# A change to a kernel

A Trainium2 kernel in Tile for eight cores. Each change is traced through the code before it is run; then its result is given, and at the end why.

## The inputs

From the reference program:

~~~python
D_MODEL = 1024
BATCH = 1
SEQ = 1024
DEPTH = 2
GRID_W = 64
CTX_LEN = 256
HEAD_DIM = 64
N_Q_HEADS = 16
N_KV_HEADS = 4
Q_PER_KV = N_Q_HEADS // N_KV_HEADS
D_ATTN = N_Q_HEADS * HEAD_DIM
D_KV = N_KV_HEADS * HEAD_DIM
D_LRU = D_MODEL
LRU_BLOCKS = 16
LRU_BLOCK = D_LRU // LRU_BLOCKS
CONV_W = 4
CONV_PAD_LEFT = 2
LRU_C = 8.0
ROPE_THETA = 10000.0
Q_BLOCK = 128
EPS = 1e-6
D_IN = 2 * D_ATTN + 2 * D_KV + 2 * D_LRU + 2 * D_MODEL
kernel_name = "hybrid_gqa_rglru_dit_trunk"
_drawn_inputs = setup_float32
def setup_float32(seed: int = 0) -> dict:
    key = jax.random.key(0)
    ks = jax.random.split(key, 20)
    def nrm(k, shape, s):
        return jax.random.normal(k, shape, jnp.float32) * s
    a0 = jax.random.uniform(ks[14], (DEPTH, 2, D_LRU), jnp.float32, minval=0.9, maxval=0.999)
    return {
        "x": nrm(ks[0], (BATCH, SEQ, D_MODEL), 1.0),
        "c": nrm(ks[1], (BATCH, D_MODEL), 1.0),
        "ctx": nrm(ks[2], (BATCH, CTX_LEN, D_MODEL), 1.0),
        "c_ctx": nrm(ks[3], (D_MODEL,), 1.0),
        "norm_g": 1.0 + nrm(ks[4], (DEPTH, D_MODEL), 0.05),
        "w_mod": nrm(ks[5], (DEPTH, D_MODEL, 3 * D_MODEL), 0.5 * D_MODEL ** -0.5),
        "b_mod": nrm(ks[6], (DEPTH, 3 * D_MODEL), 0.01),
        "w_in": nrm(ks[7], (DEPTH, D_MODEL, D_IN), D_MODEL ** -0.5),
        "q_norm_g": 1.0 + nrm(ks[8], (DEPTH, HEAD_DIM), 0.05),
        "k_norm_g": 1.0 + nrm(ks[9], (DEPTH, HEAD_DIM), 0.05),
        "conv_w": nrm(ks[10], (DEPTH, CONV_W, D_LRU), CONV_W ** -0.5),
        "conv_b": nrm(ks[11], (DEPTH, D_LRU), 0.01),
        "lru_gate_w": nrm(ks[12], (DEPTH, 2, 2, LRU_BLOCKS, LRU_BLOCK, LRU_BLOCK), LRU_BLOCK ** -0.5),
        "lru_gate_b": nrm(ks[13], (DEPTH, 2, 2, D_LRU), 0.01),
        "lru_lambda": jnp.log(a0) - jnp.log1p(-a0),
        "w_a_out": nrm(ks[15], (DEPTH, D_ATTN, D_MODEL), D_ATTN ** -0.5),
        "w_b_out": nrm(ks[16], (DEPTH, D_LRU, D_MODEL), D_LRU ** -0.5),
        "w_out": nrm(ks[17], (DEPTH, D_MODEL, D_MODEL), D_MODEL ** -0.5),
    }
def setup_float32(seed=0):
    import zlib
    import numpy as np
    out = dict(_drawn_inputs(seed))
    spreads = {}
    factors = {'ctx': 6.576,
     'c_ctx': 3.161,
     'norm_g': 3.872,
     'b_mod': 5.01,
     'q_norm_g': 8.0,
     'k_norm_g': 8.0,
     'conv_b': 8.0,
     'lru_gate_b': 8.0}
    for name, (base, spread) in spreads.items():
        noise = np.random.default_rng([zlib.crc32(name.encode()), seed]).standard_normal(out[name].shape)
        drawn = base * np.exp(spread * noise) if base else spread * noise
        out[name] = __import__('jax').numpy.asarray(drawn.astype(out[name].dtype))
    for name, factor in factors.items():
        out[name] = (out[name] * factor).astype(out[name].dtype)
    return out
def setup_inputs():
    return {k: jnp.asarray(v).astype(jnp.bfloat16) for k, v in setup_float32(0).items()}
~~~

## The kernel

This version passes the check below.

~~~python
import numpy as np
import concourse.bass as bass
from concourse import mybir
AF = mybir.ActivationFunctionType
OP = mybir.AluOpType
AX = mybir.AxisListType
F32 = mybir.dt.float32
F16 = mybir.dt.float16
BF = mybir.dt.bfloat16
I32 = mybir.dt.int32
G8 = [list(range(8))]
EPS = 1e-6
def input_shard_spec():
    ax = ("core_a", "core_b", "hbm")
    return {"x": (None, ax, None), "ctx": (None, ax, None)}
def _rope_tables():
    freqs = 10000.0 ** (-np.arange(16, dtype=np.float64) / 16)
    p = np.arange(128)
    tab = np.zeros((128, 8, 2, 32), np.float32)
    for t in range(8):
        rows = 2 * t + p // 64
        cols = p % 64
        ang = np.concatenate([rows[:, None] * freqs, cols[:, None] * freqs], 1)
        tab[:, t, 0] = np.cos(ang)
        tab[:, t, 1] = np.sin(ang)
    return tab.reshape(128, 512)
def kernel(tc, ins, outs):
    nc = tc.nc
    pid = nc.sync.partition_id()
    kvh = pid // 2
    V, S, P, T = nc.vector, nc.scalar, nc.gpsimd, nc.tensor
    def after(inst, dep):
        tc.add_manual_dep(
            inst.ins, dep.ins.name,
            mybir.DependencyInfo(mybir.DependencyClass.Sync, mybir.DependencyReason.DATA),
            reason="keep the exchange ahead of the bulk load",
        )
    id32_d = nc.inline_tensor(np.eye(128, dtype=np.float32), name="id32c")
    rope_d = nc.inline_tensor(_rope_tables(), name="ropec")
    from contextlib import ExitStack
    from itertools import islice
    with ExitStack() as st:
        sb = st.enter_context(tc.sbuf_pool(name="sb", bufs=1))
        sb3 = st.enter_context(tc.sbuf_pool(name="sb3", bufs=3))
        sb2 = st.enter_context(tc.sbuf_pool(name="sb2", bufs=2))
        ps_1 = st.enter_context(tc.psum_pool(name="ps_1", bufs=3))
        ps_2 = st.enter_context(tc.psum_pool(name="ps_2", bufs=2))
        ps_p = st.enter_context(tc.psum_pool(name="ps_p", bufs=3))
        ps_t = ps_1
        sbp = st.enter_context(tc.sbuf_pool(name="sbp", bufs=6))
        def wv(*streams):
            live = [[g, n, 0] for g, n in streams]
            while live:
                x = min(live, key=lambda e: (e[2] + 0.5) / e[1])
                x[2] += 1
                if next(x[0], x) is x:
                    live.remove(x)
                else:
                    yield
        def weave(*streams):
            for _ in wv(*streams):
                pass
        def pj():
            return ps_p.tile([128, 512], F32, name="pj", tag="pj")
        def s1t():
            return ps_1.tile([128, 512], F32, name="s1", tag="s1")
        def s2t():
            return ps_2.tile([128, 2, 256], F32, name="s2")
        csl = bass.ds(pid * 128, 128)
        prc = sb.tile([16, 128], BF, name="prc")
        pra = sb.tile([22, 128], BF, name="pra")
        prb = sb.tile([22, 128], BF, name="prb")
        id32 = sb.tile([128, 128], F32, name="id32")
        id16 = sb.tile([128, 128], F16, name="id16")
        idb = sb.tile([128, 128], BF, name="idb")
        xin = sb.tile([128, 1024], BF, name="xin", tag="zaA")
        cin = sb.tile([32, 1024], BF, name="cin", tag="zaB")
        wmod = [sb.tile([128, 8, 3, 128], BF, name=f"wmod{l}", tag="tr" if l == 0 else "a") for l in range(2)]
        rope = sb.tile([128, 8, 2, 32], F32, name="rope")
        gqk = sb.tile([128, 2, 2, 64], F32, name="gqk")
        gqkb = sb.tile([128, 2, 2, 64], BF, name="gqkb")
        def load_wmod(l):
            wm = ins["w_mod"][l].rearrange("(k p) c -> p k c", p=128)
            return [nc.sync.dma_start(out=wmod[l][:, :, t, :], in_=wm[:, :, bass.ds(pid * 128 + t * 1024, 128)]) for t in range(3)]
        warm = sb.tile([128, 1], F32, name="warm")
        V.memset(warm[:], 0.0)
        S.activation(warm[:], warm[:], AF.Tanh)
        nc.scalar.dma_start(out=xin[:], in_=ins["x"][0])
        load_wmod(0)
        nc.scalar.dma_start(out=id32[:], in_=id32_d[:, :])
        nc.scalar.dma_start(out=cin[:], in_=ins["ctx"][0])
        nc.scalar.dma_start(out=prc[0:8, :], in_=ins["c"][0].rearrange("(k p) -> k p", p=128))
        nc.scalar.dma_start(out=prc[8:16, :], in_=ins["c_ctx"].rearrange("(k p) -> k p", p=128))
        nc.sync.dma_start(out=pra[16:22, :], in_=ins["b_mod"].rearrange("l (t c) -> (l t) c", t=3)[:, csl])
        nc.sync.dma_start(out=pra[0:16, :], in_=ins["norm_g"].rearrange("l (k p) -> (l k) p", p=128))
        def load_cols(l, dep1=None, dep2=None):
            wi = ins["w_in"][l].rearrange("(k p) c -> p k c", p=128)
            wt = sb.tile([128, 8, 384], BF, name="wt")
            wu = sb.tile([128, 8, 256], BF, name="wu")
            def ld(dst, src, dep=None):
                i = nc.sync.dma_start(out=dst, in_=src)
                if dep is not None:
                    after(i, dep)
            ld(wt[:, :, 64:128], wi[:, :, bass.ds(kvh * 64 + 1024, 64)])
            ld(wt[:, :, 0:64], wi[:, :, bass.ds(kvh * 64 + 1280, 64)])
            def rest():
                ld(wt[:, :, 128:256], wi[:, :, bass.ds(pid * 128, 128)], dep1)
                ld(wt[:, :, 256:384], wi[:, :, bass.ds(pid * 128 + 1536, 128)], dep1)
            def rest2(dep2):
                ld(wu[:, :, 0:128], wi[:, :, bass.ds(pid * 128 + 2560, 128)], dep2)
                ld(wu[:, :, 128:256], wi[:, :, bass.ds(pid * 128 + 3584, 128)], dep2)
            if dep1 is None:
                rest()
                rest2(None)
            return wt, wu, rest, rest2
        def load_big(l, deps):
            wi = ins["w_in"][l].rearrange("(k p) c -> p k c", p=128)
            ws = []
            for src, dep in zip((wi[:, :, 4608:5632], wi[:, :, 5632:6656],
                        ins["w_b_out"][l].rearrange("(k p) c -> p k c", p=128),
                        ins["w_a_out"][l].rearrange("(k p) c -> p k c", p=128),
                        ins["w_out"][l].rearrange("(k p) c -> p k c", p=128)), deps):
                w = sb3.tile([128, 8, 1024], BF, name="big")
                after(nc.sync.dma_start(out=w[:], in_=src), dep)
                ws.append(w)
            return ws
        cols = load_cols(0, dep1=True)
        nc.sync.dma_start(out=prb[0:8, :], in_=ins["conv_w"].rearrange("l j c -> (l j) c")[:, csl])
        nc.sync.dma_start(out=prb[8:10, :], in_=ins["conv_b"][:, csl])
        nc.sync.dma_start(out=prb[10:18, :], in_=ins["lru_gate_b"].rearrange("l d g c -> (l d g) c")[:, csl])
        nc.sync.dma_start(out=prb[18:22, :], in_=ins["lru_lambda"].rearrange("l d c -> (l d) c")[:, csl])
        nc.sync.dma_start(out=rope[:], in_=rope_d[:, :].rearrange("p (t s f) -> p t s f", t=8, s=2))
        nc.sync.dma_start(out=gqkb[:, 0, :, :], in_=ins["k_norm_g"][:, :].partition_broadcast(128))
        nc.sync.dma_start(out=gqkb[:, 1, :, :], in_=ins["q_norm_g"][:, :].partition_broadcast(128))
        def newton(y, x, shape, tag):
            c = 0.703952253
            t = sb.tile(shape, F32, name=tag)
            V.tensor_scalar(out=t[:].bitcast(I32), in0=x.bitcast(I32), scalar1=1, scalar2=None, op0=OP.arith_shift_right)
            V.tensor_scalar(out=y.bitcast(I32), in0=t[:].bitcast(I32), scalar1=-1.0, scalar2=1595932665.0, op0=OP.mult, op1=OP.add)
            for m, a in ((-1.0, 2.38924456), (-0.5 * c * c * c, 1.5 * c)):
                V.tensor_tensor(out=t[:], in0=y, in1=y, op=OP.mult)
                V.scalar_tensor_tensor(out=t[:], in0=t[:], scalar=m, in1=x, op0=OP.mult, op1=OP.mult)
                V.scalar_tensor_tensor(out=y, in0=t[:], scalar=a, in1=y, op0=OP.add, op1=OP.mult)
        ones = sb.tile([128, 128], BF, name="ones")
        xT = sb.tile([128, 8, 160], F32, name="xT0")
        xsq = sb.tile([128, 8, 160], BF, name="xsq", tag="zsB")
        rb = sb.tile([128, 160], F32, name="rb")
        xv = sb.tile([128, 160], F32, name="xv")
        pa = sb.tile([128, 38], F32, name="pa")
        modall = [sb.tile([128, 8, 3, 2], F32, name=f"modall{l}") for l in range(2)]
        s4 = sb.tile([128, 8, 2, 2], F16, name="s4")
        Gm, Sh, Gt = [], [], []
        def rsqrt_norm(xsq):
            p = s1t()
            for k in range(8):
                T.matmul(p[:, 0:160], lhsT=ones[:], rhs=xsq[:, k, :], start=k == 0, stop=k == 7)
            V.tensor_scalar(out=xv[:], in0=p[:, 0:160], scalar1=1.0 / 1024, scalar2=EPS, op0=OP.mult, op1=OP.add)
            newton(rb[:], xv[:], [128, 160], "xnt")
        def times_rb(out, x):
            for eng, a, b in ((V, 0, 2), (P, 6, 8), (V, 2, 4), (V, 4, 6)):
                eng.tensor_tensor(out=out[:, a:b, :], in0=x[:, a:b, :], in1=rb[:].unsqueeze(1).to_broadcast([128, b - a, 160]), op=OP.mult)
        def mod_mm(l):
            mp = pj()
            for t in range(3):
                for k in range(8):
                    T.matmul(mp[:, t * 4:t * 4 + 4], lhsT=wmod[l][:, k, t, :], rhs=s4[:, k, :, :], start=k == 0, stop=k == 7)
            ms = sb.tile([128, 3, 2], F32, name=f"ms{l}")
            V.tensor_reduce(out=ms[:], in_=mp[:, 0:12].rearrange("p (t c h) -> p t c h", t=3, c=2), op=OP.add, axis=AX.X)
            V.tensor_tensor(out=ms[:], in0=ms[:], in1=pa[:, 32 + 3 * l:35 + 3 * l].unsqueeze(2).to_broadcast([128, 3, 2]), op=OP.add)
            return ms
        def mod_gather(l, ms):
            with tc.collective(replica_groups=G8, shared_outs=[modall[l][:]], sems=1) as cc:
                inc = cc.remote_dma_broadcast_einops(modall[l][:], ms[:], remote_sem=cc.sems[0], repeat="R p t c -> S p R t c")
                trig = cc.last_trigger
                cc.wait_inc(cc.sems[0], inc, acquire=[modall[l][:]])
            return trig
        def mod_use(l):
            g = sb.tile([128, 8, 2], F32, name=f"gm{l}")
            V.scalar_tensor_tensor(out=g[:], in0=modall[l][:, :, 1, :], scalar=1.0, in1=pa[:, 16 + 8 * l:24 + 8 * l].unsqueeze(2).to_broadcast([128, 8, 2]), op0=OP.add, op1=OP.mult)
            Gm.append(g)
            Sh.append(modall[l][:, :, 0, :])
        def mod_gate(l):
            gt = sb.tile([128, 8, 2], F32, name=f"gt{l}")
            V.tensor_scalar(out=gt[:], in0=modall[l][:, :, 2, :], scalar1=0.25, scalar2=None, op0=OP.mult)
            Gt.append(gt)
        def bc32(ap):
            return ap.unsqueeze(2).to_broadcast([128, 8, 32])
        def send_h(Hown):
            hall = sb.tile([128, 8, 8, 160], F16, name="hall", tag="hall")
            with tc.collective(replica_groups=G8, shared_outs=[hall[:]], sems=1) as cc:
                inc = cc.remote_dma_broadcast_einops(hall[:], Hown[:], remote_sem=cc.sems[0], repeat="R p k f -> S p R k f")
                trig = cc.last_trigger
                cc.wait_inc(cc.sems[0], inc, acquire=[hall[:]])
            return hall, trig
        ET = mybir.EngineType
        order = {ET.PE, ET.DVE, ET.Activation}
        with tc.manual_schedule(engines=order):
            V.memset(ones[:], 1.0)
            V.tensor_copy(idb[:], id32[:])
            xq = [ps_1.tile([128, 1024], BF, name="xq", tag="s1") for _ in range(2)]
            for k in range(8):
                T.transpose(xq[k // 4][:, (k % 4) * 128:(k % 4 + 1) * 128], xin[:, k * 128:(k + 1) * 128], idb[:])
            xqv = [x[:, 0:512].rearrange("p (k f) -> p k f", k=4) for x in xq]
            S.activation(xsq[:, 0:4, 0:128], xqv[0], AF.Square)
            V.tensor_copy(xT[:, 4:8, 0:128], xqv[1])
            S.activation(xsq[:, 4:8, 0:128], xqv[1], AF.Square)
            V.tensor_copy(xT[:, 0:4, 0:128], xqv[0])
            cq = ps_1.tile([128, 1024], BF, name="xq", tag="s1")
            for k in range(8):
                T.transpose(cq[:, k * 32:(k + 1) * 32], cin[:, k * 128:(k + 1) * 128], idb[0:32, 0:32])
            cqv = cq[:, 0:256].rearrange("p (k f) -> p k f", k=8)
            S.activation(xsq[:, :, 128:160], cqv, AF.Square)
            V.tensor_copy(xT[:, :, 128:160], cqv)
            pa_ps = ps_t.tile([128, 1024], BF, name="tp", tag="s1")
            T.transpose(pa_ps[:, 0:16], prc[:, :], idb[0:16, 0:16])
            V.tensor_copy(pa[:, 0:16], pa_ps[:, 0:16])
            ct = sb.tile([128, 16], F32, name="ct")
            S.activation(ct[:], pa[:, 0:16], AF.Tanh, scale=0.5)
            cs = sb.tile([128, 16], F32, name="cs")
            V.scalar_tensor_tensor(out=cs[:], in0=ct[:], scalar=1.0, in1=pa[:, 0:16], op0=OP.add, op1=OP.mult)
            V.tensor_scalar(out=cs[:], in0=cs[:], scalar1=0.5, scalar2=None, op0=OP.mult)
            csv = cs[:].rearrange("p (c k) -> p k c", c=2)
            V.tensor_copy(s4[:, :, :, 0], csv)
            V.tensor_tensor(out=s4[:, :, :, 1], in0=csv, in1=s4[:, :, :, 0], op=OP.subtract)
            rsqrt_norm(xsq)
            pa_ps = ps_t.tile([128, 1024], BF, name="tp", tag="s1")
            T.transpose(pa_ps[:, 0:22], pra[:, :], idb[0:22, 0:22])
            V.tensor_copy(pa[:, 16:38], pa_ps[:, 0:22])
            ms0 = mod_mm(0)
            xn = sb.tile([128, 8, 160], F32, name="xn", tag="m1")
            times_rb(xn, xT)
        mtrig = mod_gather(0, ms0)
        with tc.manual_schedule(engines=order):
            mod_use(0)
            h = sb.tile([128, 8, 160], F16, name="hown")
            for k in range(8):
                if k < 5:
                    h_last = V.tensor_scalar(out=h[:, k, 0:128], in0=xn[:, k, 0:128], scalar1=Gm[0][:, k, 0:1], scalar2=Sh[0][:, k, 0:1], op0=OP.mult, op1=OP.add)
                else:
                    S.activation(h[:, k, 0:128], xn[:, k, 0:128], AF.Identity, scale=Gm[0][:, k, 0:1], bias=Sh[0][:, k, 0:1])
            hc_t = sb.tile([128, 8, 32], F32, name="hc_t")
            P.tensor_tensor(out=hc_t[:], in0=xn[:, :, 128:160], in1=bc32(Gm[0][:, :, 1]), op=OP.mult)
            P.tensor_tensor(out=h[:, :, 128:160], in0=hc_t[:], in1=bc32(Sh[0][:, :, 1]), op=OP.add)
        hall, trig = send_h(h)
        V.tensor_copy(id16[:], id32[:])
        mod_gate(0)
        for dst, src in ((cols[0][:, :, 128:256], 0), (cols[0][:, :, 256:384], 1536)):
            after(nc.sync.dma_start(out=dst, in_=ins["w_in"][0].rearrange("(k p) c -> p k c", p=128)[:, :, bass.ds(pid * 128 + src, 128)]), trig)
        cols[3](trig)
        lg = sb.tile([128, 8, 128], BF, name="lg")
        V.memset(lg[:], 0.0)
        for b in range(2):
            after(nc.sync.dma_start(out=lg[b * 64:b * 64 + 64, :, b * 64:b * 64 + 64], in_=ins["lru_gate_w"].rearrange("l d g h i j -> h i (l d g) j")[bass.ds(pid * 2 + b, 1)][0]), trig)
        for i in load_wmod(1):
            after(i, trig)
        big = load_big(0, [trig] * 5)
        after(V.tensor_copy(gqk[:], gqkb[:]), h_last)
        V.tensor_scalar(out=gqk[:, 1, :, :], in0=gqk[:, 1, :, :], scalar1=0.125, scalar2=None, op0=OP.mult)
        def tables(l, eng, eng2):
            A = sb.tile([128, 9, 2, 64], F32, name="tabA")
            B = sb.tile([128, 8, 2, 64], F32, name="tabB")
            ng = sb.tile([128, 2, 64], F32, name="ng")
            eng.tensor_scalar(out=ng[:], in0=gqk[:, :, l, :], scalar1=-1.0, scalar2=0.0, op0=OP.mult, op1=OP.add)
            eng.tensor_copy(A[:, 8, :, :], gqk[:, :, l, :])
            for w in range(2):
                g = gqk[:, w, l, :]
                for hf in range(2):
                    cc_ = rope[:, :, 0, hf * 16:hf * 16 + 16]
                    sn_ = rope[:, :, 1, hf * 16:hf * 16 + 16]
                    for s in range(2):
                        o = hf * 32 + s * 16
                        op_ = hf * 32 + (1 - s) * 16
                        gp = (ng[:, w, :] if s == 0 else g)[:, op_:op_ + 16]
                        eng.tensor_tensor(out=A[:, 0:8, w, o:o + 16], in0=cc_, in1=g[:, o:o + 16].unsqueeze(1).to_broadcast([128, 8, 16]), op=OP.mult)
                        eng2.tensor_tensor(out=B[:, :, w, o:o + 16], in0=sn_, in1=gp.unsqueeze(1).to_broadcast([128, 8, 16]), op=OP.mult)
            return A, B
        tab = tables(0, V, P)
        upad = sb.tile([128, 1286], F16, name="upad")
        for a, b in ((0, 2), (258, 261), (1285, 1286)):
            V.memset(upad[:, a:b], 0.0)
        V.memset(upad[:, 772:773], 0.0)
        vaug = sb.tile([128, 10, 65], F16, name="vaug")
        V.memset(vaug[:, :, 64:65], 1.0)
        kat = sb.tile([128, 10, 128], F16, name="kat")
        V.memset(kat[:, :, 127:128], 1.0)
        pb_ps = ps_t.tile([128, 1024], BF, name="tp", tag="s1")
        T.transpose(pb_ps[:, 0:22], prb[:, :], idb[0:22, 0:22])
        pb = sb.tile([128, 22], F32, name="pb")
        after(V.tensor_copy(pb[:], pb_ps[:, 0:22]), h_last)
        dconv = sb.tile([128, 8, 128], F16, name="dconv")
        for q in range(8):
            P.tensor_scalar(out=dconv[:, q, :], in0=id16[:], scalar1=pb[:, q:q + 1], scalar2=0.0, op0=OP.mult, op1=OP.add)
        lam = pb[:, 18:22]
        spa = sb.tile([128, 4], F32, name="spa")
        spb = sb.tile([128, 4], F32, name="spb")
        spc = sb.tile([128, 3, 4], F32, name="spc")
        S.activation(spa[:], lam, AF.Abs)
        S.activation(spa[:], spa[:], AF.Exp, scale=-1.0)
        S.activation(spa[:], spa[:], AF.Ln, bias=1.0)
        S.activation(warm[:], spa[:, 0:1], AF.Tanh)
        V.tensor_scalar(out=spb[:], in0=lam, scalar1=-1.0, scalar2=0.0, op0=OP.mult, op1=OP.max)
        V.tensor_tensor(out=spa[:], in0=spa[:], in1=spb[:], op=OP.add)
        V.tensor_scalar(out=spc[:, 0, :], in0=spa[:], scalar1=-4.0, scalar2=None, op0=OP.mult)
        V.tensor_scalar(out=spc[:, 1, :], in0=spa[:], scalar1=2.0, scalar2=None, op0=OP.mult)
        hgb = sb.tile([128, 8], F32, name="hgb")
        V.tensor_scalar(out=hgb[:], in0=pb[:, 10:18], scalar1=0.5, scalar2=None, op0=OP.mult)
        for l in range(2):
            last = l == 1
            tabA, tabB = tab
            wt, wu = cols[0], cols[1]
            wgA, wgB, wb, wa, wo = big
            n = 128 if last else 160
            i0 = 2 if last else 0
            hcx = sb.tile([128, 8, 256], F16, name="hcx", tag="w")
            V.tensor_copy(hcx[:].rearrange("p k (r f) -> p k r f", r=8), hall[:, :, :, 128:160].rearrange("p r k f -> p k r f"))
            def htile(i, k):
                return hall[:, i - 2, k, 0:128] if i >= 2 else hcx[:, k, i * 128:(i + 1) * 128]
            def hchunk(cn, k):
                return hcx[:, k, :] if cn == 0 else hall[:, 4 * (cn - 1):4 * cn, k, 0:128]
            ssk = sb.tile([128, 10], F32, name="ssk")
            kr = sb.tile([128, 10, 64], F32, name="kr")
            rvk = sb.tile([128, 10], F32, name="rvk")
            rk = sb.tile([128, 10], F32, name="rk")
            kdT = sb.tile([128, 1280], F16, name="kdT")
            kaT = sb.tile([128, 1280], F16, name="kaT")
            qT = sb.tile([128, 1280], F16, name="qT")
            def tpt():
                return ps_t.tile([128, 1024], F16, name="tp", tag="s1")
            def kvproj(tl):
                nt, i = len(tl), tl[0]
                p = s1t()
                pv = p[:].rearrange("p (t c) -> p t c", c=128)
                for t, ii in enumerate(tl):
                    for k in range(8):
                        T.matmul(pv[:, t, :], lhsT=htile(ii, k), rhs=wt[:, k, 0:128], start=k == 0, stop=k == 7)
                ks = pv[:, 0:nt, 64:128]
                sq = sb2.tile([128, 4, 64], F32, name="sqk")
                S.activation(sq[:, 0:nt, :], ks, AF.Square)
                V.tensor_reduce(out=ssk[:, i:i + nt], in_=sq[:, 0:nt, :], op=OP.add, axis=AX.X)
                V.tensor_scalar(out=rvk[:, i:i + nt], in0=ssk[:, i:i + nt], scalar1=1.0 / 64, scalar2=EPS, op0=OP.mult, op1=OP.add)
                newton(rk[:, i:i + nt], rvk[:, i:i + nt], [128, nt], f"rkt{i}")
                S.copy(vaug[:, i:i + nt, 0:64], pv[:, 0:nt, 0:64])
                if i < 2:
                    V.tensor_tensor(out=kr[:, 0:2, :], in0=ks, in1=tabA[:, 8, 0, :].unsqueeze(1).to_broadcast([128, 2, 64]), op=OP.mult)
                else:
                    t2 = sb2.tile([128, 4, 64], F32, name="t2")
                    V.tensor_tensor(out=kr[:, i:i + 4, :], in0=ks, in1=tabA[:, i - 2:i + 2, 0, :], op=OP.mult)
                    kv5 = ks.rearrange("p t (x s f) -> p t x s f", x=2, s=2)
                    tb5 = tabB[:, i - 2:i + 2, 0, :].rearrange("p t (x s f) -> p t x s f", x=2, s=2)
                    t5 = t2[:].rearrange("p t (x s f) -> p t x s f", x=2, s=2)
                    for s in range(2):
                        V.tensor_tensor(out=t5[:, :, :, s, :], in0=kv5[:, :, :, 1 - s, :], in1=tb5[:, :, :, s, :], op=OP.mult)
                    P.tensor_tensor(out=kr[:, i:i + 4, :], in0=kr[:, i:i + 4, :], in1=t2[:], op=OP.add)
                V.tensor_tensor(out=kr[:, i:i + nt, :], in0=kr[:, i:i + nt, :], in1=rk[:, i:i + nt].unsqueeze(2).to_broadcast([128, nt, 64]), op=OP.mult)
                P.tensor_copy(kat[:, i:i + nt, 0:64], kr[:, i:i + nt, :])
                V.tensor_tensor(out=kat[:, i:i + nt, 64:127], in0=kr[:, i:i + nt, 0:63], in1=kat[:, i:i + nt, 0:63], op=OP.subtract)
            def ktrans(tl):
                nt, i = len(tl), tl[0]
                tp = tpt()
                for t in range(nt):
                    T.transpose(tp[:, t * 128:(t + 1) * 128], kat[:, i + t, :], id16[:])
                for t in range(nt):
                    T.transpose(tp[64:128, 512 + t * 128:512 + (t + 1) * 128], kat[:, i + t, 0:64], id16[:])
                S.copy(kaT[:, i * 128:(i + nt) * 128], tp[:, 0:nt * 128])
                S.copy(kdT[64:128, i * 128:(i + nt) * 128], tp[64:128, 512:512 + nt * 128])
            ssq = sb.tile([128, 10, 2], F32, name="ssq")
            qr = sb.tile([128, 10, 2, 64], F32, name="qr", tag="m1")
            qtok = sb.tile([128, 10, 2, 64], F16, name="qtok", tag="mT")
            qat = sb.tile([128, 10, 2, 128], F16, name="qat")
            sga = sb.tile([128, 10, 128], F16, name="sga")
            gac = sb.tile([128, 10, 128], F16, name="gac", tag="zsA")
            def qproj(i):
                p = pj()
                pv = p[:].rearrange("p (t c) -> p t c", c=256)
                for t in range(2):
                    for k in range(8):
                        T.matmul(pv[:, t, :], lhsT=htile(i + t, k), rhs=wt[:, k, 128:384], start=k == 0, stop=k == 7)
                    yield
                qs = pv[:, :, 0:128]
                sq = sb2.tile([128, 4, 64], F32, name="sqk")
                S.activation(sq[:].rearrange("p (t h) d -> p t (h d)", t=2), qs, AF.Square)
                V.tensor_reduce(out=ssq[:, i:i + 2, :], in_=sq[:].rearrange("p (t h) d -> p t h d", t=2), op=OP.add, axis=AX.X)
                q4 = qs.rearrange("p t (h d) -> p t h d", h=2)
                if i < 2:
                    for t in range(2):
                        V.tensor_tensor(out=qr[:, t, :, :], in0=q4[:, t, :, :], in1=tabA[:, 8, 1, :].unsqueeze(1).to_broadcast([128, 2, 64]), op=OP.mult)
                else:
                    t2 = sb2.tile([128, 4, 64], F32, name="t2")
                    for t in range(2):
                        ti = i - 2 + t
                        V.tensor_tensor(out=qr[:, i + t, :, :], in0=q4[:, t, :, :], in1=tabA[:, ti, 1, :].unsqueeze(1).to_broadcast([128, 2, 64]), op=OP.mult)
                        s6 = q4[:, t, :, :].rearrange("p h (x s f) -> p h x s f", x=2, s=2)
                        t6 = t2[:, 2 * t:2 * t + 2, :].rearrange("p h (x s f) -> p h x s f", x=2, s=2)
                        b6 = tabB[:, ti, 1, :].rearrange("p (x s f) -> p x s f", x=2, s=2)
                        for s in range(2):
                            V.tensor_tensor(out=t6[:, :, :, s, :], in0=s6[:, :, :, 1 - s, :], in1=b6[:, :, s, :].unsqueeze(1).to_broadcast([128, 2, 2, 16]), op=OP.mult)
                    P.tensor_tensor(out=qr[:, i:i + 2, :, :].rearrange("p t h d -> p (t h) d"), in0=qr[:, i:i + 2, :, :].rearrange("p t h d -> p (t h) d"), in1=t2[:], op=OP.add)
                S.activation(sga[:, i:i + 2, :], pv[:, :, 128:256], AF.Tanh, scale=0.5)
                S.copy(gac[:, i:i + 2, :], pv[:, :, 128:256])
                yield
            def qfinish(tl):
                a, b = tl[0], tl[-1] + 1
                m = b - a
                rv = sb.tile([128, 4, 2], F32, name="rvq")
                V.tensor_scalar(out=rv[:, 0:m, :], in0=ssq[:, a:b, :], scalar1=1.0 / 64, scalar2=EPS, op0=OP.mult, op1=OP.add)
                rq = sb.tile([128, 4, 2], F32, name="rq")
                newton(rq[:, 0:m, :], rv[:, 0:m, :], [128, m, 2], f"rqt{m}")
                V.tensor_tensor(out=qtok[:, a:b, :, :], in0=qr[:, a:b, :, :], in1=rq[:, 0:m, :].unsqueeze(3).to_broadcast([128, m, 2, 64]), op=OP.mult)
                yield
                tp = tpt()
                for t in range(m):
                    T.transpose(tp[:, t * 128:(t + 1) * 128], qtok[:, a + t, :, :].rearrange("p h d -> p (h d)"), id16[:])
                S.copy(qT[:, a * 128:b * 128], tp[:, 0:m * 128])
                P.tensor_copy(qat[:, a:b, :, 0:64], qtok[:, a:b, :, :])
                P.tensor_copy(qat[:, a:b, :, 64:127], qtok[:, a:b, :, 0:63])
                P.tensor_scalar(out=sga[:, a:b, :], in0=sga[:, a:b, :], scalar1=1.0, scalar2=1.0, op0=OP.mult, op1=OP.add)
                P.tensor_tensor(out=sga[:, a:b, :], in0=sga[:, a:b, :], in1=gac[:, a:b, :], op=OP.mult)
                yield
            ztok = sb.tile([128, 10, 128], F16, name="ztok")
            nm = sb.tile([128, 10, 3, 2], F32, name="nm")
            def pass1(tiles, keych):
                for i in tiles:
                    for cn, (k0, kn) in enumerate(keych):
                        pr = (s1t(), s1t())
                        for hd in range(2):
                            hp = slice(hd * 64, hd * 64 + 64)
                            T.matmul(pr[hd][:, 0:kn], lhsT=qT[hp, i * 128:(i + 1) * 128], rhs=(kaT, kdT)[hd][hp, k0:k0 + kn], start=True, stop=True)
                        for hd in range(2):
                            V.tensor_reduce(out=nm[:, i, cn, hd:hd + 1], in_=pr[hd][:, 0:kn], op=OP.max, axis=AX.X, negate=True)
                        yield
                a, b = tiles[0], tiles[-1] + 1
                V.tensor_reduce(out=qat[:, a:b, :, 127], in_=nm[:, a:b, 0:len(keych), :].rearrange("p i c h -> p i h c"), op=OP.min, axis=AX.X)
            def prep2(tiles):
                nt = len(tiles)
                W = nt * 128
                if nt == 2:
                    qaT = sb.tile([128, 512], F16, name="qaTc", tag="hc_t")
                    qf = qaT[:]
                elif tiles[0] == 2:
                    qaT = sb.tile([128, 1024], F16, name="qaT")
                    qf = qaT[:]
                else:
                    qaT = sb.tile([128, 1024], F16, name="qaT1", tag="rope")
                    qf = qaT[:]
                tp = tpt()
                for hd in range(2):
                    for t, i in enumerate(tiles):
                        T.transpose(tp[:, (hd * nt + t) * 128:(hd * nt + t + 1) * 128], qat[:, i, hd, :], id16[:])
                V.tensor_copy(qf[:, 0:2 * W], tp[:, 0:2 * W])
                return qf
            def fin2(tiles):
                nt = len(tiles)
                W = nt * 128
                tp = tpt()
                for t, i in enumerate(tiles):
                    T.transpose(tp[:, t * 128:(t + 1) * 128], ztok[:, i, :], id16[:])
                if tiles[0] >= 2:
                    V.tensor_copy(zsA[:, tiles[0] - 2:tiles[0] - 2 + nt, 0:128], tp[:, 0:W].rearrange("p (t f) -> p t f", f=128))
                else:
                    V.tensor_copy(zsA[:, :, 128:160], tp[:, 0:256].rearrange("p (r f) -> p r f", f=32))
            def pass2(tiles, nk, qf):
                nt = len(tiles)
                W = nt * 128
                step = 512 // W
                for hd in range(2):
                    ov = None
                    pend = []
                    def pv_():
                        j, pt = pend.pop(0)
                        for e in range(step):
                            for t in range(nt):
                                T.matmul(ov[:, t, :], lhsT=pt[:, e * W + t * 128:e * W + (t + 1) * 128], rhs=vaug[:, j + e, :], start=j + e + t == 0, stop=j + e == nk - 1, skip_group_check=True)
                    for j in range(0, nk, step):
                        s_ = s2t()[:].rearrange("p a f -> p (a f)")
                        for e in range(step):
                            T.matmul(s_[:, e * W:(e + 1) * W], lhsT=kaT[:, (j + e) * 128:(j + e + 1) * 128], rhs=qf[:, hd * W:(hd + 1) * W], start=True, stop=True)
                        pt = sbp.tile([128, 512], F16, name="pt")
                        S.activation(pt[:], s_, AF.Exp)
                        pend.append((j, pt))
                        if len(pend) > 2:
                            if ov is None:
                                ov = pj()[:, 0:260].rearrange("p (t d) -> p t d", d=65)
                            pv_()
                        yield
                    if ov is None:
                        ov = pj()[:, 0:260].rearrange("p (t d) -> p t d", d=65)
                    while pend:
                        pv_()
                    rec = sb2.tile([128, 4], F32, name="rec")
                    V.reciprocal(rec[:, 0:nt], ov[:, 0:nt, 64])
                    for t, i in enumerate(tiles):
                        V.scalar_tensor_tensor(out=ztok[:, i, hd * 64:hd * 64 + 64], in0=ov[:, t, 0:64], scalar=rec[:, t:t + 1], in1=sga[:, i, hd * 64:hd * 64 + 64], op0=OP.mult, op1=OP.mult)
            kch = [(0, 512), (512, 512), (1024, 256)]
            g0, g1, g2 = [2, 3, 4, 5], [6, 7, 8, 9], [0, 1]
            CH = [(0, 256), (256, 512), (768, 512)]
            UOFF = [2, 261, 773]
            uc = sb.tile([128, 1280], F16, name="uc")
            sgb = sb.tile([128, 1280], F16, name="sgb")
            gbc = sb.tile([128, 1280], F16, name="gbc", tag="zsB")
            c0 = 256 if last else 0
            def uproj(cn):
                t0, N = CH[cn]
                p = pj()
                for k in range(8):
                    T.matmul(p[:, 0:N], lhsT=wu[:, k, 0:128], rhs=hchunk(cn, k), start=k == 0, stop=k == 7)
                    if k == 3:
                        yield
                S.copy(upad[:, UOFF[cn]:UOFF[cn] + N], p[:, 0:N])
                yield
            def gbproj(cn):
                t0, N = CH[cn]
                p = pj()
                for k in range(8):
                    T.matmul(p[:, 0:N], lhsT=wu[:, k, 128:256], rhs=hchunk(cn, k), start=k == 0, stop=k == 7)
                    if k == 3:
                        yield
                S.activation(sgb[:, t0:t0 + N], p[:, 0:N], AF.Tanh, scale=0.5)
                S.copy(gbc[:, t0:t0 + N], p[:, 0:N])
                yield
            def conv():
                for cn, (t0, N) in enumerate(CH):
                    p = pj()
                    for j in range(4):
                        o_ = UOFF[cn] - 2 + j
                        T.matmul(p[:, 0:N], lhsT=dconv[:, l * 4 + j, :], rhs=upad[:, o_:o_ + N], start=j == 0, stop=j == 3)
                    S.activation(uc[:, t0:t0 + N], p[:, 0:N], AF.Identity, bias=pb[:, 8 + l:9 + l])
                    yield
            L = {}
            def gates(d):
                if d == 0:
                    L["tr"] = sb.tile([128, 2, 1280], F32, name="tr")
                    L["ti"] = sb.tile([128, 2, 1280], F16, name="ti", tag="ti")
                    L["a"] = sb.tile([128, 2, 1280], F32, name="a", tag="a")
                tr, ti_, a_ = L["tr"], L["ti"], L["a"]
                c_ = l * 2 + d
                for g in range(2):
                    q = l * 4 + d * 2 + g
                    for cn, (t0, N) in enumerate(CH):
                        p = pj()
                        T.matmul(p[:, 0:N], lhsT=lg[:, q, :], rhs=uc[:, t0:t0 + N], start=True, stop=True)
                        S.activation((tr if g == 0 else ti_)[:, d, t0:t0 + N], p[:, 0:N], AF.Tanh, scale=0.5, bias=hgb[:, q:q + 1])
                        yield
                S.activation(a_[:, d, :], tr[:, d, :], AF.Exp, scale=spc[:, 0, c_:c_ + 1], bias=spc[:, 0, c_:c_ + 1])
                S.activation(tr[:, d, :], tr[:, d, :], AF.Tanh, scale=spc[:, 1, c_:c_ + 1], bias=spc[:, 1, c_:c_ + 1])
                P.tensor_scalar(out=ti_[:, d, :], in0=ti_[:, d, :], scalar1=1.0, scalar2=1.0, op0=OP.mult, op1=OP.add)
                P.tensor_tensor(out=ti_[:, d, :], in0=ti_[:, d, :], in1=uc[:], op=OP.mult)
                yield
            def lru_tail():
                tr, ti_, a_ = L["tr"], L["ti"], L["a"]
                w_ = sb.tile([128, 2, 1280], F16, name="w", tag="w")
                P.tensor_scalar(out=sgb[:, c0:], in0=sgb[:, c0:], scalar1=1.0, scalar2=1.0, op0=OP.mult, op1=OP.add)
                P.tensor_tensor(out=sgb[:, c0:], in0=sgb[:, c0:], in1=gbc[:, c0:], op=OP.mult)
                for d in range(2):
                    V.scalar_tensor_tensor(out=w_[:, d, :], in0=a_[:, d, :], scalar=1.0, in1=tr[:, d, :], op0=OP.add, op1=OP.mult)
                    yield
                    V.tensor_tensor(out=w_[:, d, :], in0=w_[:, d, :], in1=ti_[:, d, :], op=OP.mult)
                    if d == 0:
                        V.tensor_tensor_scan(w_[:, 0, :], a_[:, 0, :], w_[:, 0, :], 0.0, op0=OP.mult, op1=OP.add)
                        yield
                V.tensor_tensor_scan(w_[:, 1, 0:256][:, ::-1], a_[:, 1, 0:256][:, ::-1], w_[:, 1, 0:256][:, ::-1], 0.0, op0=OP.mult, op1=OP.add)
                V.tensor_copy(warm[:], w_[:, 1, 0:1])
                V.tensor_tensor_scan(w_[:, 1, 256:1280][:, ::-1], a_[:, 1, 256:1280][:, ::-1], w_[:, 1, 256:1280][:, ::-1], warm[:], op0=OP.mult, op1=OP.add)
                yield
                V.tensor_tensor(out=w_[:, 0, c0:], in0=w_[:, 0, c0:], in1=w_[:, 1, c0:], op=OP.add)
                if not last:
                    V.tensor_tensor(out=zsB[:, :, 128:160], in0=w_[:, 0, 0:256].rearrange("p (r f) -> p r f", r=8), in1=sgb[:, 0:256].rearrange("p (r f) -> p r f", r=8), op=OP.mult)
                V.tensor_tensor(out=zsB[:, :, 0:128], in0=w_[:, 0, 256:].rearrange("p (r f) -> p r f", r=8), in1=sgb[:, 256:].rearrange("p (r f) -> p r f", r=8), op=OP.mult)
                yield
            def a2a(dst, src):
                with tc.collective(replica_groups=G8, shared_outs=[dst[:]], sems=1) as cc:
                    inc = cc.remote_dma_broadcast_einops(dst[:], src[:], remote_sem=cc.sems[0], rearrange="R p S f -> S p R f")
                    trig = cc.last_trigger
                    cc.wait_inc(cc.sems[0], inc, acquire=[dst[:]])
                return trig
            def seq(*gens):
                for g in gens:
                    yield from g
            gmt = sb.tile([128, 16, 160], F16, name="gmt", tag="gmt")
            def gmerge():
                for c in range(0, 16, 2):
                    p = pj()
                    for e in range(2):
                        for k in range(8):
                            T.matmul(p[:, e * n:e * n + n], lhsT=(wgA if c < 8 else wgB)[:, k, (c % 8 + e) * 128:(c % 8 + e + 1) * 128], rhs=h[:, k, 0:n], start=k == 0, stop=k == 7)
                    S.activation(gmt[:, c:c + 2, 0:n], p[:, 0:2 * n].rearrange("p (e f) -> p e f", e=2), AF.Tanh, scale=0.5)
                    yield
            def run(*gens):
                for _ in seq(*gens):
                    pass
            if last:
                run(gmerge())
            for tl in (g0, g1, g2):
                kvproj(tl)
            run(qproj(2), qproj(4))
            for tl in (g0, g1, g2):
                ktrans(tl)
            run(qfinish(g0), uproj(1), uproj(2), uproj(0))
            p1g0, p1g1 = pass1(g0, kch), pass1(g1, kch)
            if not last:
                ms1 = mod_mm(1)
            weave((p1g0, 12), (seq(qproj(6), qproj(8), qfinish(g1), conv(), gates(0)), 18))
            qf0 = prep2(g0)
            side = [gates(1)] + ([] if last else [qproj(0), qfinish(g2), gbproj(0)]) + [gbproj(1), gbproj(2)]
            weave((pass2(g0, 10, qf0), 20), (p1g1, 12), (seq(*side), 11 if last else 18))
            S.activation(L["tr"][:], L["tr"][:], AF.Sqrt, scale=0.25)
            if not last:
                mod_gather(1, ms1)
                mod_use(1)
                mod_gate(1)
                tab = tables(1, P, P)
            zsA = sb.tile([128, 8, n], F16, name="zsA", tag="zsA")
            zsB = sb.tile([128, 8, n], F16, name="zsB", tag="zsB")
            zaA = sb.tile([128, 8, n], F16, name="zaA", tag="zaA")
            zaB = sb.tile([128, 8, n], F16, name="zaB", tag="zaB")
            qf1 = prep2(g1)
            p2g1 = pass2(g1, 10, qf1)
            side = [(lru_tail(), 6)]
            if not last:
                def ctx_attn():
                    yield from pass1(g2, [(0, 256)])
                    yield from pass2(g2, 2, prep2(g2))
                    fin2(g2)
                side += [(ctx_attn(), 4), (gmerge(), 8)]
            weave((p2g1, 20), *side)
            fin2(g0)
            a2a(zaB, zsB)
            fin2(g1)
            ztrig = a2a(zaA, zsA)
            m1 = sb.tile([128, 8, 160], F32, name="m1")
            def yb():
                for c in range(8):
                    p = pj()
                    for k in range(8):
                        T.matmul(p[:, 0:n], lhsT=wb[:, k, c * 128:(c + 1) * 128], rhs=zaB[:, k, :], start=k == 0, stop=k == 7)
                    V.scalar_tensor_tensor(out=m1[:, c, 0:n], in0=gmt[:, 8 + c, 0:n], scalar=1.0, in1=p[:, 0:n], op0=OP.add, op1=OP.mult)
                    yield
            run(yb())
            mT = sb.tile([128, 8, 160], F16, name="mT", tag="mT")
            for c in range(8):
                p = pj()
                for k in range(8):
                    T.matmul(p[:, 0:n], lhsT=wa[:, k, c * 128:(c + 1) * 128], rhs=zaA[:, k, :], start=k == 0, stop=k == 7)
                m2 = sb2.tile([128, 160], F32, name="m2")
                V.scalar_tensor_tensor(out=m2[:, 0:n], in0=gmt[:, c, 0:n], scalar=1.0, in1=p[:, 0:n], op0=OP.add, op1=OP.mult)
                V.tensor_tensor(out=mT[:, c, 0:n], in0=m1[:, c, 0:n], in1=m2[:, 0:n], op=OP.add)
            if not last:
                xsq = sb.tile([128, 8, 160], BF, name="xsq", tag="zsB")
                xn = sb.tile([128, 8, 160], F32, name="xn", tag="m1")
                for c in range(8):
                    p = pj()
                    for k in range(8):
                        T.matmul(p[:, 0:160], lhsT=wo[:, k, c * 128:(c + 1) * 128], rhs=mT[:, k, :], start=k == 0, stop=k == 7)
                    V.scalar_tensor_tensor(out=xT[:, c, 0:128], in0=p[:, 0:128], scalar=Gt[0][:, c, 0:1], in1=xT[:, c, 0:128], op0=OP.mult, op1=OP.add)
                    V.scalar_tensor_tensor(out=xT[:, c, 128:160], in0=p[:, 128:160], scalar=Gt[0][:, c, 1:2], in1=xT[:, c, 128:160], op0=OP.mult, op1=OP.add)
                    S.activation(xsq[:, c, :], xT[:, c, :], AF.Square)
                    P.tensor_scalar(out=xn[:, c, 0:128], in0=xT[:, c, 0:128], scalar1=Gm[1][:, c, 0:1], scalar2=0.0, op0=OP.mult, op1=OP.add)
                    P.tensor_scalar(out=xn[:, c, 128:160], in0=xT[:, c, 128:160], scalar1=Gm[1][:, c, 1:2], scalar2=0.0, op0=OP.mult, op1=OP.add)
                cols = load_cols(1)
                rsqrt_norm(xsq)
                times_rb(xn, xn)
                h = sb.tile([128, 8, 160], F16, name="hown")
                P.tensor_tensor(out=h[:, :, 128:160], in0=xn[:, :, 128:160], in1=bc32(Sh[1][:, :, 1]), op=OP.add)
                for k in range(8):
                    if k in (2, 4, 6, 7):
                        S.activation(h[:, k, 0:128], xn[:, k, 0:128], AF.Identity, bias=Sh[1][:, k, 0:1])
                    else:
                        V.tensor_scalar(out=h[:, k, 0:128], in0=xn[:, k, 0:128], scalar1=Sh[1][:, k, 0:1], scalar2=None, op0=OP.add)
                hall, trig = send_h(h)
                big = load_big(1, [ztrig, ztrig, trig, trig, trig])
            else:
                oown = sb.tile([128, 1024], BF, name="oown", tag="ztok")
                oall = sb.tile([128, 2, 8, 512], BF, name="oall", tag="hall")
                xg = sb.tile([128, 2, 1024], F32, name="xg", tag="a")
                for b in range(2):
                    p = pj()
                    p2 = pj()
                    for e in range(4):
                        k = b * 4 + e
                        T.transpose(p[:, e * 128:(e + 1) * 128], xT[:, k, 0:128], id32[:])
                        T.matmul(p2[:, e * 128:(e + 1) * 128], lhsT=Gt[1][:, k, 0:1].to_broadcast([128, 128]), rhs=id32[:], start=True, stop=True)
                    S.copy(xg[:, 0, b * 512:(b + 1) * 512], p[:])
                    S.copy(xg[:, 1, b * 512:(b + 1) * 512], p2[:])
                for b in range(2):
                    p = pj()
                    for k in range(8):
                        T.matmul(p[:], lhsT=mT[:, k, 0:128], rhs=wo[:, k, b * 512:(b + 1) * 512], start=k == 0, stop=k == 7)
                    tmp = sb.tile([128, 512], F32, name="otmp", tag="qat")
                    V.tensor_tensor(out=tmp[:], in0=p[:], in1=xg[:, 1, b * 512:(b + 1) * 512], op=OP.mult)
                    V.tensor_tensor(out=oown[:, b * 512:(b + 1) * 512], in0=tmp[:], in1=xg[:, 0, b * 512:(b + 1) * 512], op=OP.add)
                    with tc.collective(replica_groups=G8, shared_outs=[oall[:, b, :, :]], sems=1) as cc:
                        inc = cc.remote_dma_broadcast_einops(oall[:, b, :, :], oown[:, b * 512:(b + 1) * 512], remote_sem=cc.sems[0], repeat="R p f -> S p R f")
                        cc.wait_inc(cc.sems[0], inc, acquire=[oall[:, b, :, :]])
                    (nc.sync if b == 0 else nc.scalar).dma_start(out=outs[0][0].rearrange("(r p) c -> p r c", p=128)[:, :, b * 512:(b + 1) * 512], in_=oall[:, b, :, :])
~~~

## The check

Each version is built for the chip and then run in the instruction-level simulator with its race detector on. The run must end, and the outputs must be finite and agree with the reference within bounds. A version can fail by a data race, a semaphore race, a deadlock, NaN or inf, wrong values, a read of memory that it has not written, or a refusal by the build. The simulator fills memory that was never written with NaN and refuses most reads of bytes that still belong to an earlier tile. Tile gives a tile its slot at its first write; tiles of one tag take their slots in the order in which the code first writes them, while other ready work may be reordered; a deadlock over slots is found when the kernel is built. The race detector takes semaphore waits and drains, with what follows from them, as order. Queue order serves between TensorE's matmuls and transposes, except in the row-tile case below; on another engine it does not order a compute instruction's write after an earlier compute instruction's read, whatever the distance. It also counts as data races, when nothing orders them, two engines on one PSUM bank and 32-partition quadrant, reads included; two matmuls from different row tiles of one tiling mode into one bank and quadrant; and two Pool instructions in which different Q7 cores both read or both write the same 16 partitions, the cores being counted from each operand's start partition. A wait on an engine's compute instruction covers its earlier compute instructions. Most reads of SBUF or PSUM bytes last written under another tensor's name are refused, padding included.

## Change 1, to the kernel above

~~~diff
--- before.py
+++ after.py
@@ -256,12 +256,15 @@
         big = load_big(0, [trig] * 5)
         after(V.tensor_copy(gqk[:], gqkb[:]), h_last)
         V.tensor_scalar(out=gqk[:, 1, :, :], in0=gqk[:, 1, :, :], scalar1=0.125, scalar2=None, op0=OP.mult)
-        def tables(l, eng, eng2):
+        def tables(l, eng, eng2, dep=None):
+            def aft(i):
+                if dep is not None:
+                    after(i, dep)
             A = sb.tile([128, 9, 2, 64], F32, name="tabA")
             B = sb.tile([128, 8, 2, 64], F32, name="tabB")
             ng = sb.tile([128, 2, 64], F32, name="ng")
-            eng.tensor_scalar(out=ng[:], in0=gqk[:, :, l, :], scalar1=-1.0, scalar2=0.0, op0=OP.mult, op1=OP.add)
-            eng.tensor_copy(A[:, 8, :, :], gqk[:, :, l, :])
+            aft(eng.tensor_scalar(out=ng[:], in0=gqk[:, :, l, :], scalar1=-1.0, scalar2=0.0, op0=OP.mult, op1=OP.add))
+            aft(eng.tensor_copy(A[:, 8, :, :], gqk[:, :, l, :]))
             for w in range(2):
                 g = gqk[:, w, l, :]
                 for hf in range(2):
@@ -271,8 +274,8 @@
                         o = hf * 32 + s * 16
                         op_ = hf * 32 + (1 - s) * 16
                         gp = (ng[:, w, :] if s == 0 else g)[:, op_:op_ + 16]
-                        eng.tensor_tensor(out=A[:, 0:8, w, o:o + 16], in0=cc_, in1=g[:, o:o + 16].unsqueeze(1).to_broadcast([128, 8, 16]), op=OP.mult)
-                        eng2.tensor_tensor(out=B[:, :, w, o:o + 16], in0=sn_, in1=gp.unsqueeze(1).to_broadcast([128, 8, 16]), op=OP.mult)
+                        aft(eng.tensor_tensor(out=A[:, 0:8, w, o:o + 16], in0=cc_, in1=g[:, o:o + 16].unsqueeze(1).to_broadcast([128, 8, 16]), op=OP.mult))
+                        aft(eng2.tensor_tensor(out=B[:, :, w, o:o + 16], in0=sn_, in1=gp.unsqueeze(1).to_broadcast([128, 8, 16]), op=OP.mult))
             return A, B
         tab = tables(0, V, P)
         upad = sb.tile([128, 1286], F16, name="upad")
@@ -607,7 +610,6 @@
                 mod_gather(1, ms1)
                 mod_use(1)
                 mod_gate(1)
-                tab = tables(1, P, P)
             zsA = sb.tile([128, 8, n], F16, name="zsA", tag="zsA")
             zsB = sb.tile([128, 8, n], F16, name="zsB", tag="zsB")
             zaA = sb.tile([128, 8, n], F16, name="zaA", tag="zaA")
@@ -626,6 +628,8 @@
             a2a(zaB, zsB)
             fin2(g1)
             ztrig = a2a(zaA, zsA)
+            if not last:
+                tab = tables(1, P, P, ztrig)
             m1 = sb.tile([128, 8, 160], F32, name="m1")
             def yb():
                 for c in range(8):
~~~

### Trace

1. The diff, hunk by hunk.
- Hunk 1: `tables` gains `dep=None` and a helper `aft` that calls `after(i, dep)`. The instructions making `ng` and `A[:, 8, :, :]` are wrapped. Tags: `tabA`, `tabB`, `ng`; reads `gqk`.
- Hunk 2: the two `tensor_tensor` calls in the loops are wrapped. They write `A[:, 0:8, ...]` and `B`, and read `rope`, `gqk`, `ng`.
- Hunk 3: `tab = tables(1, P, P)` is removed from its place after `mod_gate(1)` and before `prep2(g1)`.
- Hunk 4: `tab = tables(1, P, P, ztrig)` is added after `ztrig = a2a(zaA, zsA)`, under `if not last`.

2. Hunk 1, layer-0 call. `tab = tables(0, V, P)` passes no `dep`, so `aft` does nothing and the first call makes the same instructions with the same operands. `after` needs an object with `.ins`; the code already uses `after(V.tensor_copy(gqk[:], gqkb[:]), h_last)`, so engine calls return one. `dep` will be `cc.last_trigger`, and `after(nc.sync.dma_start(...), trig)` already uses such a value. Legal on both sides.

3. Hunk 2, counts. The loops run w = 0, 1; hf = 0, 1; s = 0, 1, giving 8 A writes and 8 B writes. First trip: o = 0, op_ = 16. A middle trip, w = 0, hf = 1, s = 1: o = 48, op_ = 32. Last trip, w = 1, hf = 1, s = 1: o = 48, op_ = 32. With the two first instructions, the layer-1 call makes 18 Pool instructions, each with a Sync edge from `ztrig`. All operands are SBUF and start at partition 0, so Pool may take them, and each Q7 core reads and writes its own 16 partitions. Shapes and offsets are unchanged.

4. Are the inputs still there at the new place? `gqk` has its own tag and no later tile of that name. `ng` is written inside the call before it is read. `rope` is declared `rope = sb.tile([128, 8, 2, 32], F32, name="rope")` in pool `sb`, whose `bufs=1`, so its tag is `rope`. That tag is named once more, in `prep2`: `qaT = sb.tile([128, 1024], F16, name="qaT1", tag="rope")`. Both tiles take 2048 bytes per partition: 8·2·32·4 and 1024·2. One slot serves both, so the order of uses has to be followed.

5. Which calls of `prep2` take that branch? `prep2(g0)`: nt = 4, `tiles[0] == 2`, so tag `qaT`. `prep2(g2)`: nt = 2, so tag `hc_t`. `prep2(g1)`: nt = 4, `tiles[0] == 6`, so the last branch, tag `rope`. It is called in both layers by `qf1 = prep2(g1)`. Its first write is `V.tensor_copy(qf[:, 0:2 * W], tp[:, 0:2 * W])`, with W = 512, covering all 1024 columns.

6. Order before the change, layer 0. `tables(1, P, P)` stood above `qf1 = prep2(g1)`. Its reads `cc_` and `sn_` of `rope` were the last accesses to that tile. The layer-0 `qaT1` could take the slot once they ended, and nothing they needed came from `qaT1`.

7. Order after the change, layer 0. `qf1 = prep2(g1)` is written first; the 16 reads of `rope` come after `ztrig`. A tile's release depends on all its accessors, so the release of `rope` now waits on those 16 Pool instructions. `qaT1` cannot get the single slot until that release.

8. Question: could the scheduler run the 16 reads ahead of the copy into `qaT1`, since other ready work may be reordered? Each carries the Sync edge from `ztrig` made by `aft`, so none is ready before the trigger of `a2a(zaA, zsA)`. What that trigger needs is followed backward:
- It sends `zsA`, via `cc.remote_dma_broadcast_einops(dst[:], src[:], ...)`.
- Columns 4 to 7 of `zsA` are written by `fin2(g1)`: `tiles[0] - 2` is 4, nt = 4.
- `fin2(g1)` transposes `ztok[:, i, :]` for i = 6..9.
- `ztok` for these tiles is written by `pass2(g1, 10, qf1)`, from `ov`, from `pt`, from the exponential of `s_`.
- `s_` is `T.matmul(... rhs=qf[:, hd * W:(hd + 1) * W] ...)`, where `qf` is `qaT1`.
So the trigger comes after the write into `qaT1`.

9. The ring is closed. `qaT1`'s first write waits for the release of `rope`; the release waits for the `tables(1)` reads; these wait for `ztrig`; `ztrig` waits for `zsA`, for `ztok`, for the scores, for `qaT1`. No member can be issued first. No second slot exists, since `sb` has `bufs=1`. The edge is a plain dependency, so no scheduling choice removes it.

10. Could the cycle instead show as a read of foreign bytes, with `qaT1` written over `rope` and the table reads meeting it? That would need `rope` released before its last accessor. The release is tied to all accessors, including ones written later than `prep2(g1)`, so the slot is never handed over. The failure is a wait, and it is met when slots are assigned in the build.

11. Remaining places. `tabA` and `tabB` for layer 1 reuse the single slots of layer 0, whose last readers are `kvproj` and `qproj`, ended before either a2a, so these slots add no second ring. Their consumers, the layer-1 `kvproj` and `qproj`, come later than `tables(1)` in the text. The removed block carried no semaphore; `mod_gather(1, ms1)` and its wait remain. Layer 1 skips the new block by `if not last`. Space does not grow.

12. Weighing. One fault stands: the slot of tag `rope` in layer 0, certain on every schedule since both halves are forced, one by the single slot and one by the explicit edge. No race or value question is reached before it. The forecast is a deadlock over slots, reported while the kernel is built.

Verdict before the run: it deadlocks (chance of passing: 3 in 100).

### Result

The version deadlocked.

~~~text
concourse.bass_interp.DeadlockException: Deadlock detected!
Tile big_305 (needed by I-306, InstDMACopy from kernel.py::124) is waiting for a slot of tag 'big' (without tag= or offset=, a tile's tag is its name) of pool 'sb3' (bufs=3); all of that tag's slots are held by big_299, big_301, big_303.
Tile qaT1_1273 (needed by I-1283, InstTensorCopy from kernel.py::452) is waiting for a slot of tag 'rope' of pool 'sb' (bufs=1); all of that tag's slots are held by rope_127.
If the tiles on a line above must be live at the same time, raise bufs= for their tag or give some of them another tag.
Core 0, ins I-308, InstDMACopy from kernel.py::124 deadlocked waiting for instruction I-306, InstDMACopy from kernel.py::124 to start in instruction I-308
Core 0, ins I-1285, InstMatmult from kernel.py::479 deadlocked waiting for instruction I-1283, InstTensorCopy from kernel.py::452 to complete in instruction I-1285
Core 0, ins I-1287, InstActivation from kernel.py::481 deadlocked waiting for instruction I-1285, InstMatmult from kernel.py::479 to complete in instruction I-1287
Core 0, ins I-1307, InstMatmult from kernel.py::479 deadlocked waiting for instruction I-1283, InstTensorCopy from kernel.py::452 to complete in instruction I-1307
Core 0, ins I-1307, InstMatmult from kernel.py::479 deadlocked waiting for instruction I-1285, InstMatmult from kernel.py::479 to start in instruction I-1307
Core 0, ins I-1309, InstActivation from kernel.py::481 deadlocked waiting for instruction I-1307, InstMatmult from kernel.py::479 to complete in instruction I-1309
Core 0, ins I-1309, InstActivation from kernel.py::481 deadlocked waiting for instruction I-1287, InstActivation from kernel.py::481 to start in instruction I-1309
Core 0, ins I-1315, InstMatmult from kernel.py::479 deadlocked waiting for instruction I-130
~~~

## Trying a fix

Steps 7 to 9 found it: qaT1_1273, first written by I-1283, waits for the `rope` slot held by rope_127. Line big_305 is likely downstream. A repair can free `qaT1` of that slot; tag `qaT` has the size, and its readers need nothing later.

~~~diff
--- before.py
+++ after.py
@@ -444,5 +444,5 @@
                     qf = qaT[:]
                 else:
-                    qaT = sb.tile([128, 1024], F16, name="qaT1", tag="rope")
+                    qaT = sb.tile([128, 1024], F16, name="qaT1", tag="qaT")
                     qf = qaT[:]
                 tp = tpt()
~~~

`rope` keeps its slot alone, so the delayed table reads hold nothing back. `qaT1` waits only for the `pass2(g0)` matmuls, which never need `qaT1`; layer 1's `qaT` waits for layer 0's `pass2(g1)`, earlier in the text. Both tiles take 2048 bytes, so space does not grow. The risk left is a fault hidden behind the first, in the `big` slots or the Pool edges from `ztrig`; both look acyclic. Chance of passing: 93 in 100.

The patched version passed the check.

The run confirms that taking `qaT1` off the slot of `rope` ends the deadlock, and it bears out that the `big_305` wait was downstream; the patched version was not run on a chip. The patch cures the fault and keeps the whole change. It gives up an overlap: the copy in `prep2(g1)` may no longer start before the matmuls of `pass2(g0)` have read `qaT`. A tag of its own for `qaT1` would keep that overlap for 2048 more bytes per partition, if they fit.

## Why change 1 failed

A tile's slot is handed on only after all its accessors, those written further down the code included. That is the scheduler's rule; the single slot comes from the code and the message. Before the change, `tables(1, P, P)` stood above `prep2(g1)` and carried no edge from `ztrig`, so `rope` could be freed without any result of `qaT1`.

On a chip. The build stops while the instructions are being ordered, so no program exists and nothing reaches a chip.

The trace in hindsight. Steps 4 to 9 decided it, and they hold: the shared tag, the branch taken by `prep2(g1)`, the new last readers of `rope`, and the chain from `ztrig` back to `qaT1`. Step 7's count of 16 reads of `rope` holds, since each of the 16 products reads `cc_` or `sn_`.

Step 10's doubt, a read of foreign bytes instead of a wait, is settled by the message. Step 11's slots `tabA` and `tabB` do not appear among the waiting tiles, and the patched version passes with them as the change left them.

To carry over. When a change delays the last reads of a tile behind a later event, list the later tiles of its tag that cannot get a slot until this tile is released, and check that the event needs none of them. With one slot these are all the later tiles of the tag; with more slots there can still be such tiles.
